# A change to a kernel

A Trainium2 kernel in raw Bass. Each change is traced through the code before it is run; then its result is given, and at the end why.

## The inputs

From the reference program:

~~~python
D_MODEL = 1024
BATCH = 1
SEQ = 512
DEPTH = 2
GRID_W = 64
CTX_LEN = 256
HEAD_DIM = 64
ROPE_BASE = 10000.0
EPS = 1e-6
NEG_INF = -1e30
ATTN_SCALE = HEAD_DIM ** -0.5
Q_BLOCK = 128
CHUNK = 128
A_GROUPS = 4
A_GROUP_DIM = 128
A_WIDTH = A_GROUPS * A_GROUP_DIM
B_HEADS = 4
B_QK_WIDTH = 2 * B_HEADS * HEAD_DIM
B_V_DIM = 2 * HEAD_DIM
B_V_WIDTH = B_HEADS * B_V_DIM
KV_START = 2 * A_WIDTH + B_QK_WIDTH
EVEN_IN = 2 * A_WIDTH + 2 * B_QK_WIDTH + B_V_WIDTH
EVEN_OUT = A_WIDTH + B_V_WIDTH
C_HEADS = 16
C_KV_HEADS = 4
C_GROUP = C_HEADS // C_KV_HEADS
WINDOW = 128
C_Q_WIDTH = C_HEADS * HEAD_DIM
C_KV_WIDTH = C_KV_HEADS * HEAD_DIM
C_IN = C_Q_WIDTH + 2 * C_KV_WIDTH
FFN_HIDDEN = ((8 * D_MODEL + 3 * 256 - 1) // (3 * 256)) * 256
N_EVEN = (DEPTH + 1) // 2
N_ODD = DEPTH // 2
ALPHA = (2 * DEPTH) ** 0.25
BETA = (8 * DEPTH) ** -0.25
LN_EPS = 1e-6
D_FF = ((math.ceil(8 * D_MODEL / 3) + 255) // 256) * 256
RWKV_HEAD = 64
D_A = 3 * D_MODEL // 4
H_A = D_A // RWKV_HEAD
def setup_inputs(seed=0):
    out = dict(first_inputs(seed))
    for name, value in second_inputs(seed + 1).items():
        if name != "x":
            out[name + "_2"] = value
    return out
def setup_inputs(seed=0):
    import zlib
    import numpy as np
    out = dict(_drawn_inputs(seed))
    spreads = {}
    factors = {'norm1_g': 8.0,
     'norm2_g': 6.718,
     'sgu_b': 3.604,
     'diff_lq1': 200.0,
     'diff_lk1': 4.423,
     'diff_lq2': 4.447,
     'diff_subln_g': 8.0,
     'odd_sink': 8.0,
     'final_g': 2.812,
     'ctx_2': 14.806,
     'ada_b_2': 5.44,
     'ev_w2_2': 8.0,
     'ev_a0_2': 8.0,
     'ev_a2_2': 6.339,
     'ev_k_k_2': 170.932,
     'ev_k_a_2': 6.936,
     'ev_r_k_2': 3.054,
     'ev_lnx_g_2': 200.0,
     'ev_lnx_b_2': 200.0,
     'ev_pool_scale_2': 37.187,
     'od_rpb_2': 64.0}
    for name, (base, spread) in spreads.items():
        noise = np.random.default_rng([zlib.crc32(name.encode()), seed]).standard_normal(out[name].shape)
        drawn = base * np.exp(spread * noise) if base else spread * noise
        out[name] = __import__('jax').numpy.asarray(drawn.astype(out[name].dtype))
    for name, factor in factors.items():
        out[name] = (out[name] * factor).astype(out[name].dtype)
    return out
~~~

## The kernel

This version passes the check below. Parts that the changes do not touch are left out, as marked.

~~~python
import math
from contextlib import ExitStack
import concourse.bass as bass
from concourse import mybir
F32 = mybir.dt.float32
F32R = mybir.dt.float32r
ALU = mybir.AluOpType
ACT = mybir.ActivationFunctionType
AX = mybir.AxisListType
P = 128
D = 1024
KC = D // P
LAT, CTX = 512, 256
TOK = LAT + CTX
HEAD = 64
# ... lines 16 to 20 left out
RING = 4
RING_SLOTS = 5
RING_FLOATS = 5632
EPS = 1e-6
GN_EPS = 64e-5
ALPHA = 4 ** 0.25
LAM_INIT = 0.8 - 0.6 * math.exp(-0.3 * 0)
SCALE = HEAD ** -0.5
RC = 64
NCH = TOK // RC
# ... lines 31 to 44 left out
PAIRCOL = {n: c for c, n in enumerate(["mu0r", "mu0k", "mu0v", "mu1r", "mu1k", "mu1v", "w0_0", "w0_1", "a0_0", "a0_1",
                                       "k_k", "k_a", "r_k", "lnx_g", "lnx_b"])}
NPAIR = len(PAIRCOL)
ROWCOL = {"lam": 0, "sink": 256, "sgu_b": 272}
NROWS = 784
class Stage:
    def __init__(self, k, name):
        self.k, self.name = k, name
# ... lines 53 to 59 left out
        self.block = self.stack.enter_context(k.nc.Block(f"{self.name}_{k.stage_no}", no_gpsimd_drain=True))
        k.stage_no += 1
        return self
    def sem(self, name):
        s = self.k.nc.alloc_semaphore(f"{self.name}_{self.k.stage_no}_{name}", num=self.ids.pop(0))
        self.mine.append(s)
        return s
    def sb(self, name, shape, dtype=F32):
        return self.k.tmp.enter_context(self.k.nc.sbuf_tensor(f"{self.name}_{self.k.stage_no}_{name}", shape, dtype))
    def clear_last(self, pool):
        if self.clear:
            pool.drain()
            pool.sem_clear(range(self.clear[0], self.clear[-1] + 1))
# ... lines 73 to 76 left out
class Feed:
    def __init__(self, k, plan, ring, name):
        self.plan, self.at = plan, 0
        self.ring = ring
        self.landed = [k.nc.alloc_semaphore(f"{name}_landed{s}") for s in range(RING_SLOTS)]
        self.used = [k.nc.alloc_semaphore(f"{name}_used{s}") for s in range(RING_SLOTS)]
        base = [0] * RING_SLOTS
        self.base = []
        for _, n, pattern in plan:
# ... lines 86 to 89 left out
        _, _, pattern = self.plan[stage]
        slot = pattern[j][0]
        before = self.base[stage][slot] + sum(1 for e in pattern[:j] if e[0] == slot)
        return slot, before, sum(1 for e in pattern if e[0] == slot)
    def issue(self, sp, stage, i, ahead=None, only=None):
        for j, (slot, src, mul, off) in enumerate(self.plan[stage][2]):
# ... lines 96 to 102 left out
            if mul is None:
                sp.dma_start(self.ring[:, slot, :], src).then_inc(self.landed[slot], 16)
# ... lines 105 to 107 left out
            sp.dma_start(self.ring[:, slot, 0:w], t).then_inc(self.landed[slot], 16)
    def program(self, sp, side=None):
        s = self.at
        n = self.plan[s][1]
        self.issue(sp, s, 0, ahead=False)
# ... lines 113 to 123 left out
    def wait(self, pe, i, j):
        slot, before, per = self.count(self.at, j)
        pe.wait_ge(self.landed[slot], 16 * per * i + 16 * (before + 1))
        return slot
    def done(self, matmul, j):
        matmul.then_inc(self.used[self.count(self.at, j)[0]], 1)
    def wait_done(self, eng, i, j):
# ... lines 131 to 143 stand in the diff
        feed = self.k.feed
        slot, before, per = feed.count(feed.at, j)
# ... lines 146 to 164 stand in the diff
        pairs = ((0, 0), (0, 1), (1, 0))
        for n, (a, b) in enumerate(pairs):
            mm = pe.matmul(dst, weights[a], values[b], start=first and n == 0, stop=last and n == 2)
        return mm
class VectorProducts:
    def __init__(self, k, st, names):
        self.k, self.names = k, names
        self.vec = st.sb("mod_vec", [P, KC, 32])
        self.zeroed, self.vec_ready = st.sem("mod_zeroed"), st.sem("mod_vec_ready")
    def scalar(self, act):
        act.wait_ge(self.zeroed, 1)
        for s, name in enumerate(self.names):
            ins = act.activation(self.vec[:, :, s], col(self.k, name, 0, KC), ACT.Silu)
        ins.then_inc(self.vec_ready, 1)
    def clear(self, dve):
        dve.memset(self.vec[:, :, :], 0.0).then_inc(self.zeroed, 1)
    def product(self, pe, acc, c, weights):
        q = c % 4
        return pe.matmul(acc[32 * q:32 * q + 32, :], self.vec[:, c, :], weights, start=c < 4, stop=c >= 4)
class ModulationProducts(VectorProducts):
    def __init__(self, k, st, names):
        super().__init__(k, st, names)
        self.pick4, self.pick = st.sb("mod_pick4", [P, 4, 2]), st.sb("mod_pick", [P, 2])
        self.pick_landed, self.pick_ready = st.sem("mod_pick_landed"), st.sem("mod_pick_ready")
    def load(self, sp):
        picked = self.k.io["ident"].rearrange("p (q r) -> p q r", q=4)[:, :, 0:2]
        sp.dma_start(self.pick4[:, :, :], picked).then_inc(self.pick_landed, 16)
    def vector(self, dve):
        self.clear(dve)
        self.add_picks(dve)
# ... lines 195 to 200 left out
    def turn(self, pe, bank, at, rows, n):
        return pe.matmul(bank[:, bass.ds(at, 2)], rows[:, n * P:(n + 1) * P], self.pick[:, :], start=True, stop=True)
class SideModulation:
    def __init__(self, k, st, names, groups=6 * D // 512, bank=6, at=0):
        self.k, self.groups = k, groups
        self.products = ModulationProducts(k, st, names)
        self.rows = st.sb("side_rows", [P, 512])
        self.rows_copied, self.turned = st.sem("side_rows_copied"), st.sem("side_turned")
        self.bank, self.acc = k.ps[:, bank, at:at + 8 * groups], k.ps[:, 7, :]
# ... lines 210 to 225 left out
    def turn(self, pe, group):
        pe.wait_ge(self.rows_copied, group + 1)
        if isinstance(group, int) and group == 0:
            pe.wait_ge(self.products.pick_ready, 1)
        for n in range(4):
            mm = self.products.turn(pe, self.bank, 8 * group + 2 * n, self.rows, n)
        mm.then_inc(self.turned, 1)
    def finish(self, dve, dst, bias):
        dve.wait_ge(self.turned, self.groups)
        both = self.bank.rearrange("p (n s) -> p n s", s=2)
        for s in range(2):
            dve.tensor_tensor(dst[:, :, s], both[:, :, s], bias, ALU.add)
def spans(tokens):
    return [(0, LAT, 0), (LAT, TOK, 1)] if tokens == TOK else [(0, LAT, 0)]
class K:
    pass
def program(nc, io, out):
    k = K()
    k.nc = nc
    k.io = io
    k.stage_no = 0
    with ExitStack() as ctx:
        def sb(name, shape):
            return ctx.enter_context(nc.sbuf_tensor(name, shape, F32))
        k.h = sb("h", [P, KC, TOK])
        k.ring_flat = sb("ring", [P, RING_FLOATS])
        k.ring = k.ring_flat[:, 0:RING_SLOTS * KC * P].rearrange("p (s w) -> p s w", s=RING_SLOTS)
        k.small = sb("small", [P, NSMALL])
        k.mod, k.mod_next = sb("mod_even", [P, 6 * KC, 2]), sb("mod_odd", [P, 6 * KC, 2])
        k.ones = sb("ones", [P, P])
# ... lines 256 to 262 stand in the diff
        k.column_mask = sb("column_mask", [P, 3, 32])
        k.pair_landed = nc.alloc_semaphore("pair_landed")
        k.bias_landed = [nc.alloc_semaphore(f"bias_landed{j}") for j in range(4)]
        k.feed = Feed(k, weight_plan(io), k.ring, "weights")
        k.side = Feed(k, side_plan(io), None, "side")
        first = max(s.num for s in k.side.used) + 1
        k.sem_pools = [range(first, first + 58), range(first + 58, first + 116)]
        k.padded = nc.dram_tensor("padded_bias", (16 * DR, PADW), F32).ap()
# ... lines 271 to 278 stand in the diff
            project_in(k, "diff_in", DIFF_WORK, 5, TOK, rope=True)
        with ExitStack() as k.tmp:
# ... lines 281 to 293 left out
        with mixer(k, True, TOK, lora=True):
# ... lines 295 to 300 left out
        project_out(k, TOK, 2, False, restore=True)
# ... lines 302 to 315 left out
class mixer:
    def __init__(self, k, split, mo_tokens, qkv=None, lora=False):
        self.k, self.split, self.mo_tokens, self.qkv, self.lora = k, split, mo_tokens, qkv, lora
    def __enter__(self):
# ... lines 320 to 328 left out
        if self.lora:
            wide = lambda name: k.mo_stack.enter_context(k.nc.sbuf_tensor(f"{name}{k.stage_no}", [P, 2, TOK], F32R))
            k.lora = (wide("lora_high"), wide("lora_low"), k.mo_stack.enter_context(k.nc.sbuf_tensor(f"lora_gate{k.stage_no}", [P, TOK], F32)))
# ... lines 332 to 334 left out
def open_mo(k, tokens):
    k.mo = k.mo_stack.enter_context(k.nc.sbuf_tensor(f"mo{k.stage_no}", [P, KC, tokens], F32))
class channel_mixer(mixer):
    def __init__(self, k, tokens):
        self.k, self.tokens = k, tokens
# ... lines 340 to 348 left out
        k.hn, k.cross = (highs[0], lows[0]), (highs[1], lows[1])
def stream_buffers(k, stack, split):
    new = lambda name, dt: stack.enter_context(k.nc.sbuf_tensor(f"{name}{k.stage_no}", [P, KC, TOK], dt))
    k.split = split
    k.hn = (new("hn_high", F32R), new("hn_low", F32R)) if split else new("hn", F32)
# ... lines 354 to 357 left out
WINDOW_WORK = [("key", [8], 0), ("key", [9], 1)] + [("q", [i], i) for i in range(8)] + [("v", [10, 11], 0)]
NEIGHBOUR_FEATURES = [(kind, [base + i], i) for i in range(8) for kind, base in (("q", 0), ("key", 8))]
NEIGHBOUR_WORK = (NEIGHBOUR_FEATURES[0:5] + [("v", [16, 17, 18, 19], 0)] + NEIGHBOUR_FEATURES[5:11] +
                  [("v", [20, 21, 22, 23], 4)] + NEIGHBOUR_FEATURES[11:16])
# ... lines 362 to 369 stand in the diff
        pairs = d[:, :, 0:(HALF - 1) * P].rearrange("(h q n) p (c w) -> h c q p n w", h=2, q=2, w=2 * P)
        singles = d.rearrange("(h n) p (c w) -> h c p n w", h=2, w=P)
# ... lines 372 to 376 left out
        source = {"g": lambda n: g[pair_chunk(n)], "u": lambda n: u[pair_chunk(n)],
                  "d": down}
# ... lines 379 to 386 stand in the diff
        out(io["odd_out"]), ffn(io["ffn_g1"], io["ffn_u1"], io["ffn_d1"]),
        ("lora", 1, [(n % 4, rw, 0, 18 + j) for n, j in enumerate(LORA_ORDER)]),
        ("rwkv_in", 1, [((1 + n) % RING, rw, 0, tile) for n, tile in enumerate(RWKV_TILES)]),
        out(io["ev_out"]), ffn(io["ffn_g2"], io["ffn_u2"], io["ffn_d2"]),
        ("neighbour", 1, [(j % RING, nw, 0, tile) for j, tile in enumerate(entry_tiles(NEIGHBOUR_WORK))]),
        out(io["od_out"]), ffn(io["ffn_g3"], io["ffn_u3"], io["ffn_d3"]),
    ]
def side_plan(io):
    late = ("late", 8, [(s, io["ada0"], 4, 16 + s) for s in range(SIDE)])
    return [late] + [("side", 1, [(s % 2, io[w], 0, s) for s in range(48)]) for w in ("ada1", "ada2", "ada3")]
def col(k, name, at=0, n=1):
    a = COL[name][0] + at
# ... lines 399 to 490 stand in the diff
    sp.wait_ge(k.bias_sem, 16)
# ... lines 492 to 503 left out
        mm = pe.matmul(k.ps[32 * i:32 * i + 32, bank, 0:q], k.ones[:, 0:32], values[:, q * i:q * (i + 1)], start=first, stop=last)
    return mm
class StreamSums:
    def __init__(self, k, st, tokens, bank, updated, base, squares=None, per=1):
        self.per = per
        self.k, self.tokens, self.bank, self.updated, self.base, self.sq = k, tokens, bank, updated, base, squares
        self.squared, self.summed = st.sem("stream_squared"), st.sem("stream_summed")
    def scalar(self, act, c):
        act.wait_ge(self.updated, self.base + self.per * (c + 1))
        if c >= len(self.sq):
            act.wait_ge(self.summed, c - len(self.sq) + 1)
        act.activation(self.sq[c % len(self.sq)], self.k.h[:, c, 0:self.tokens], ACT.Square).then_inc(self.squared, 1)
# ... lines 516 to 524 left out
    def __init__(self, k, st, tokens):
        self.k, self.n, self.q = k, tokens, tokens // 4
        self.pick, self.picks_ready = st.sb("pick", [P, 4, P], F32R), st.sem("picks_ready")
        self.factor = st.sb("factor", [P, self.q])
        self.high, self.low = st.sb("factor_high", [P, self.q], F32R), st.sb("factor_low", [P, self.q], F32R)
# ... lines 530 to 556 left out
class NormedStream:
    crosses = False
    def __init__(self, k, st, tokens, scale_at, shift_at, gain, offset=None, kept=False, context=False, by_columns=False,
                 squares=None, root_stays=False, rooted=False, bank=6, r=2, vectors=None):
        self.rooted = rooted
        self.k, self.tokens, self.normed = k, tokens, LAT if context else tokens
        self.scale_at, self.shift_at, self.gain, self.offset = scale_at, shift_at, gain, offset
        self.kept, self.context, self.by_columns = kept, context, by_columns
        self.sums = None if rooted else TokenSums(k, st, self.normed)
        if self.crosses:
            st.sb("norm_pad", [P, 2 * tokens - 4 * P - 3 * tokens // 4])
        self.sq = st.sb("norm_sq", [P, 4, tokens if self.crosses else TOK]) if squares is None else squares
# ... lines 569 to 572 left out
        self.bank, self.root = bank, region(k, r, self.normed)
        self.squared, self.summed = st.sem("norm_squared"), st.sem("norm_summed")
        self.var_ready, self.root_ready = st.sem("norm_var_ready"), st.sem("norm_root_ready")
        self.split_ready, self.spread, self.scaled = st.sem("norm_root_split"), st.sem("norm_root_spread"), st.sem("norm_stream_scaled")
        self.high_ready, self.low_ready, self.low_pool = st.sem("norm_stream_high"), st.sem("norm_stream_low"), st.sem("norm_low_pool")
        self.by_pool = () if by_columns else (2, 4, 6)
# ... lines 579 to 587 left out
    def load(self, sp):
        if self.context:
            sp.dma_start(self.k.h[:, :, LAT:TOK], self.k.io["ctx2"]).then_inc(self.landed, 16)
    def wait(self, pe, c):
        if c in self.by_pool:
            pe.wait_ge(self.low_pool, self.by_pool.index(c) + 1)
        else:
            pe.wait_ge(self.low_ready, c + 1 - sum(1 for e in self.by_pool if e < c))
    def after_split(self, pool):
        pool.wait_ge(self.split_ready, 1)
    def gpsimd(self, pool, only=None):
        k, n = self.k, self.tokens
        for c in self.by_pool if only is None else (only,):
            pool.wait_ge(self.high_ready, c + 1)
            pool.tensor_tensor(k.hn[1][:, c, 0:n], self.sq[:, c % 4, 0:n], k.hn[0][:, c, 0:n].bitcast(F32),
                               ALU.subtract).then_inc(self.low_pool, 1)
# ... lines 604 to 627 left out
    def roots(self, act):
        act.wait_ge(self.var_ready, 1)
        act.activation(self.sums.factor[:, :], self.sums.factor[:, :], ACT.Sqrt).then_inc(self.root_ready, 1)
    def high(self, act, chunks=range(KC)):
# ... lines 632 to 677 left out
        n, sums = self.normed, self.sums
# ... lines 679 to 694 left out
    def factor(self, dve, meanwhile=None):
        sums = self.sums
# ... lines 697 to 737 left out
    def keep(self, dve):
# ... lines 739 to 743 left out
        if self.context:
            ins = dve.tensor_scalar(k.h[:, :, n:TOK], k.h[:, :, n:TOK], ALPHA, None, ALU.mult)
        for c in range(KC if self.offset is not None else 0):
            ins = dve.tensor_scalar(k.h[:, c, 0:n], k.h[:, c, 0:n], self.keeps[:, 1, c:c + 1], None, ALU.add)
        ins.then_inc(self.keep_done, 1)
        dve.drain()
def rms_stream(k, st, tokens, which, layer, kind=NormedStream, **more):
    scale_at, shift_at, gain = (1, 0, "norm1") if which == "mixer" else (4, 3, "norm2")
    return kind(k, st, tokens, scale_at, shift_at, col(k, gain, layer * KC, KC), **more)
def layer_stream(k, st, tokens, which, n, kind=NormedStream, **more):
    scale_at, shift_at = (1, 0) if which == "mixer" else (4, 3)
    return kind(k, st, tokens, scale_at, shift_at, col(k, "ln_g", n * KC, KC), col(k, "ln_b", n * KC, KC), kept=True, **more)
def early_products(k, pe, norm, split, tiles):
    LAG = 2
    for step in range(KC + LAG * (len(tiles) - 1)):
        for low in range(2):
            if step < KC and low:
                norm.wait(pe, step)
            elif step < KC:
                pe.wait_ge(norm.high_ready, step + 1)
            for n, (e, dst, tokens) in enumerate(tiles):
                c = step - LAG * n
                if not 0 <= c < KC:
                    continue
                if c == 0 and low:
# ... lines 769 to 775 stand in the diff
                        pe.matmul(dst[:, a:b], split.low[:, slot, cols], values, start=False, stop=False)
                        mm = pe.matmul(dst[:, a:b], high, k.hn[1][:, c, a:b], start=False, stop=c == KC - 1)
                    else:
                        pe.matmul(dst[:, a:b], high, values, start=c == 0, stop=False)
                if c == KC - 1 and low:
                    mm.then_inc(split.products, 1)
def layer_norm(k, tokens, which, bank):
    with ExitStack() as k.tmp, Stage(k, "layernorm") as st:
        sums = TokenSums(k, st, tokens)
        sq = st.sb("sq", [P, 4, TOK])
        mean_split, mean_spread, centred = st.sem("mean_split"), st.sem("mean_spread"), st.sem("centred")
        squared, summed, var_ready, root_ready = st.sem("squared"), st.sem("summed"), st.sem("var_ready"), st.sem("root_ready")
        split_ready, spread, scaled = st.sem("split_ready"), st.sem("spread"), st.sem("scaled")
# ... lines 789 to 791 left out
        def _(pool):
            st.clear_last(pool)
        @st.block.tensor
        def _(pe):
            pe.wait_ge(mean_split, 1)
            sums.spread(pe, mean).then_inc(mean_spread, 1)
            for c in range(KC):
                pe.wait_ge(squared, c + 1)
                sums.add(pe, 1, sq[:, c % 4, 0:tokens], c == 0, c == KC - 1).then_inc(summed, 1)
            pe.wait_ge(split_ready, 1)
            sums.spread(pe, rstd).then_inc(spread, 1)
# ... lines 803 to 830 left out
def tile_products(k, pe, i, j, dst, src, tokens, split=None, chunks=range(KC), first=True, last=True, between=None):
    slot = split.wait(pe, i, j) if split else k.feed.wait(pe, i, j)
    for a, b, _ in spans(tokens):
# ... lines 834 to 849 left out
    for a, b, _ in spans(tokens):
# ... lines 851 to 854 left out
    for a, b, _ in spans(tokens):
# ... lines 856 to 859 left out
    slot = split.wait(pe, i, j)
# ... lines 861 to 870 left out
        cols = slice(c * P, (c + 1) * P)
        mm = split.products_of(pe, dst, (src[0][:, c, ts], src[1][:, c, ts]),
                               (split.high[:, slots, cols], split.low[:, slots, cols]), c == 0, c == KC - 1)
    return mm
def project_out(k, tokens, gate_at, squares, restore=False):
    with ExitStack() as k.tmp, Stage(k, "project") as st:
        split, table = Split(k, st, 2), st.sb("table", [P, 1])
        mixed = st.sb("mixed_high", [P, KC, tokens], F32R), st.sb("mixed_low", [P, KC, tokens], F32R)
        high_ready, low_ready = st.sem("mixed_high_ready"), st.sem("mixed_low_ready")
        updated, restored = st.sem("stream_updated"), st.sem("stream_restored")
        sq = st.sb("sq", [P, 2, tokens]) if squares else None
        sums = StreamSums(k, st, tokens, 6, updated, 0, [sq[:, 0, :], sq[:, 1, :]] if squares else None)
        @st.block.sync
        def _(sp):
            if restore:
                sp.dma_start(k.h[:, :, :], k.saved_h).then_inc(restored, 16)
            k.feed.program(sp)
        @st.block.gpsimd
        def _(pool):
            st.clear_last(pool)
            pool.wait_ge(low_ready, KC)
            for n in range(1, KC):
                split.write_low(pool, n // 4, n % 4)
# ... lines 894 to 952 left out
        ins = dve.scalar_tensor_tensor(out=hs, in0=region(k, r)[:, a:b], scalar=k.mod[:, bass.ds(n + gate_at * KC, 1), s],
                                       in1=hs, op0=ALU.mult, op1=ALU.add)
    return ins
class SideTurns:
    GROUPS = 6 * D // 512
    def __init__(self, k, st, names, bank):
        self.k = k
        self.products = VectorProducts(k, st, names)
        self.turned = st.sb("side_turned", [P, 512])
        self.parts = st.sb("side_parts", [P, 32 * self.GROUPS])
        self.acc_read = st.sem("side_acc_read")
        self.acc = k.ps[:, bank, :]
# ... lines 965 to 971 left out
        slot = side.wait(pe, 0, tile)
# ... lines 973 to 979 left out
        dst = self.parts[:, 32 * group:32 * group + 32].rearrange("p (b s) -> p b s", s=2)
# ... lines 981 to 1012 left out
OPERAND_AT = {name: e for e, name in enumerate(OPERANDS)}
# ... lines 1014 to 1034 left out
        row, cols = {"b11": (c, slice(0, h)), "t4": (c, slice(h, n)), "b21": (c + 4, slice(0, h)), "b22": (c + 4, slice(h, n))}[name]
# ... lines 1036 to 1076 left out
        high, low = (x[:, :, c, :] for x in self.k.cross)
# ... lines 1078 to 1082 left out
        high, low = (x[:, 0:4, self.half:self.tokens] for x in self.k.hn)
# ... lines 1084 to 1094 left out
    def __init__(self, k, st):
        self.k = k
        self.high, self.low = (st.sb(name, [P, self.SLOTS, 512], F32R) for name in ("high", "low"))
        self.sums = st.sb("sums", [P, 4, 512])
        self.products, self.high_ready, self.low_ready = st.sem("products"), st.sem("high_ready"), st.sem("low_ready")
        self.sums_ready = st.sem("sums_ready")
# ... lines 1101 to 1156 left out
    def wait(self, pe, e):
        pe.wait_ge(self.low_ready, e + 1)
        return e % self.SLOTS
# ... lines 1160 to 1226 left out
        def _(sp):
            if next_c:
                for tile in range(2):
                    side.issue(sp, side.at, 0, only=tile)
            feed.program(sp)
# ... lines 1232 to 1497 left out
            def multiply(n):
                dve.wait_ge(gated, n + 1)
                dve.tensor_tensor(gate(n), gate(n), upper[:, :], ALU.mult).then_inc(multiplied, 1)
# ... lines 1501 to 1576 left out
def project_in(k, name, work, slots, q_tokens, rope=False, more=None, stream=None):
    feed = k.feed
    T = TOK // P
# ... lines 1580 to 1593 left out
        def place(n):
            kind, _, i = work[n]
            return (k.q[:, i, :], q_tokens, SCALE) if kind == "q" else (k.key[:, i, :], TOK, 1.0)
# ... lines 1597 to 1716 left out
class PairAttention:
# ... lines 1718 to 1733 left out
    def load(self, sp):
        sp.dma_start(self.ident[:, :], self.k.io["ident"]).then_inc(self.ident_landed, 16)
# ... lines 1736 to 1809 left out
    def gpsimd(self, pool, n):
        pool.wait_ge(self.recip_ready, 2 * n + 2)
        probs = self.probs[:, n % 2, 1, self.lead:self.lead + self.steps[n]["n"]]
        pool.tensor_scalar(probs, probs, self.recip[:, n % 2, 1:2], None, ALU.mult).then_inc(self.probs_ready[1], 1)
    def scalar(self, act):
        steps = self.steps
        def exp(n, s):
# ... lines 1817 to 1819 left out
            width = self.lead + steps[n]["n"]
            act.activation(self.probs[:, n % 2, s, 0:width], self.scores[:, s, 0:width], ACT.Exp, bias=self.negmax[:, n % 2, s:s + 1], scale=-1.0,
                           accum_out=self.sums[:, n % 2, s:s + 1]).then_inc(self.exp_done, 1)
        def copy(n, s):
# ... lines 1824 to 1826 left out
            area = self.turn_area(n, s)
            act.activation(self.turned[:, n % 2, s, 0:P * len(steps[n]["blocks"])], area, ACT.Copy).then_inc(self.turned_ready, 1)
        for n in range(len(steps) + 2):
# ... lines 1830 to 1835 left out
            if 1 <= n <= len(steps):
                copy(n - 1, 0)
    def put_out(self, dve, pair, by_columns=False):
        dve.wait_ge(self.values_done, 4 * pair + 4)
        dst, src = self.k.mo[:, pair, :], self.out(pair)
# ... lines 1841 to 1855 stand in the diff
        landed = st.sem("constants_landed")
# ... lines 1857 to 1908 stand in the diff
        def _(act):
# ... lines 1910 to 1937 stand in the diff
                    dve.bn_stats(stats[:, t, g, :], v[:, t, g * P:(g + 1) * P])
                dve.drain()
                for g in range(G):
                    ins = dve.bn_aggr(mv[:, t, g, :], stats[:, t, g, :])
            ins.then_inc(var_ready, 1)
# ... lines 1943 to 1945 left out
            for g in range(G):
                for t in range(T):
                    part = v[:, t, g * P:(g + 1) * P]
                    ins = dve.tensor_scalar(part, part, mv[:, t, g, 0:1], rstd[:, t, g:g + 1], ALU.subtract, ALU.mult)
                ins.then_inc(normed, 1)
# ... lines 1951 to 1957 stand in the diff
                dve.drain()
                dve.wait_ge(u_ready, g + 1)
                dve.tensor_tensor(mo, mo, u[:, g, :], ALU.mult).then_inc(done, 1)
    feed.at += 1
def diff_attention(k):
    H, T = 4, TOK // P
    N = H * T
    FIRST = 2 * KC
    with Stage(k, "diff") as st:
# ... lines 1967 to 1970 left out
        rows, rows_landed = st.sb("rows", [P, 4 * HEAD]), st.sem("rows_landed")
        dots, lam, gain = st.sb("dots", [P, 2]), st.sb("lam", [P, 1]), st.sb("gain", [P, 1])
# ... lines 1973 to 1976 left out
        turned = st.sb("turned", [P, 2, TOK])
# ... lines 1978 to 1980 left out
        squares, scale = st.sb("squares", [P, N]), st.sb("scale", [P, N])
# ... lines 1982 to 2073 left out
            def copy(n):
                act.wait_ge(turn_done, n + 1)
                if n >= 2:
                    act.wait_ge(values_done, n - 1)
                act.activation(turned[:, n % 2, 0:units[n]["n"]], region(k, 2, units[n]["n"]), ACT.Copy).then_inc(turned_ready, 1)
# ... lines 2079 to 2167 left out
def window_attention(k):
    with Stage(k, "window") as st:
# ... lines 2170 to 2190 left out
        N = len(steps)
# ... lines 2192 to 2195 left out
        def _(sp):
            sp.dma_start(rows[:, :], k.io["rows"][ROWCOL["sink"]:ROWCOL["sink"] + 16].partition_broadcast(P)).then_inc(landed, 16)
            sp.dma_start(mask[:, :], k.io["window_mask"]).then_inc(landed, 16)
            att.load(sp)
        @st.block.gpsimd
        def _(pool):
            st.clear_last(pool)
            for n in range(N):
                att.gpsimd(pool, n)
        @st.block.tensor
        def _(pe):
            att.tensor(pe)
        @st.block.scalar
        def _(act):
            att.scalar(act)
# ... lines 2211 to 2305 left out
        def _(pe):
            att.tensor(pe)
        @st.block.scalar
        def _(act):
            att.scalar(act)
# ... lines 2311 to 2468 left out
    def __init__(self, k, st):
        self.k = k
        self.bones, self.pick = st.sb("bones", [P, P]), st.sb("pick", [P, 4, P])
        self.zeroed, self.landed = st.sem("pick_zeroed"), st.sem("bones_landed")
# ... lines 2473 to 2481 left out
    def wait(self, eng):
        eng.wait_ge(self.landed, 144)
# ... lines 2484 to 2696 left out
        def flat(t):
            return t.rearrange("p n c -> p (n c)")
# ... lines 2699 to 3454 left out
~~~

## The check

Each version is built for the chip and then run in the instruction-level simulator with its race detector on. The run must end, and the outputs must be finite and agree with the reference within bounds. A version can fail by a data race, a semaphore race, a deadlock, NaN or inf, wrong values, a read of memory that it has not written, or a refusal by the build. The simulator fills memory that was never written with NaN and refuses most reads of bytes that still belong to an earlier tile.

## Change 1, to the kernel above

~~~diff
--- before.py
+++ after.py
@@ -131,13 +131,15 @@
         slot, before, per = self.count(self.at, j)
         eng.wait_ge(self.used[slot], per * i + before + 1)
 class Split:
-    def __init__(self, k, st, slots, width=KC * P):
-        self.k, self.slots = k, slots
+    def __init__(self, k, st, slots, width=KC * P, places=None):
+        self.k, self.slots, self.places = k, slots, places
         self.high = st.sb("high", [P, slots, width], F32R)
         self.low = st.sb("low", [P, slots, width], F32R)
         self.products, self.high_ready = st.sem("products"), st.sem("high_ready")
     def start(self, pe):
         pe.sem_inc(self.products, self.slots)
+    def place(self, j):
+        return self.places[j] if self.places else j % self.slots
     def entry(self, i, j, base):
         return len(self.k.feed.plan[self.k.feed.at][2]) * i + base + j
     def write_high(self, act, i, j, base=0):
@@ -146,19 +148,19 @@
         w = feed.plan[feed.at][2][j][1].shape[2]
         act.wait_ge(feed.landed[slot], 16 * per * i + 16 * (before + 1))
         act.wait_ge(self.products, self.entry(i, j, base) + 1)
-        act.activation(self.high[:, j % self.slots, 0:w], feed.ring[:, slot, 0:w], ACT.Copy).then_inc(self.high_ready, 1)
+        act.activation(self.high[:, self.place(j), 0:w], feed.ring[:, slot, 0:w], ACT.Copy).then_inc(self.high_ready, 1)
     def write_low(self, pool, i, j, base=0):
         feed = self.k.feed
         slot, before, per = feed.count(feed.at, j)
         w = feed.plan[feed.at][2][j][1].shape[2]
         pool.wait_ge(self.high_ready, self.entry(i, j, base) + 1)
-        pool.tensor_tensor(self.low[:, j % self.slots, 0:w], feed.ring[:, slot, 0:w],
-                           self.high[:, j % self.slots, 0:w].bitcast(F32), ALU.subtract).then_inc(feed.used[slot], 1)
+        pool.tensor_tensor(self.low[:, self.place(j), 0:w], feed.ring[:, slot, 0:w],
+                           self.high[:, self.place(j), 0:w].bitcast(F32), ALU.subtract).then_inc(feed.used[slot], 1)
     def wait(self, pe, i, j):
         feed = self.k.feed
         slot, before, per = feed.count(feed.at, j)
         pe.wait_ge(feed.used[slot], per * i + before + 1)
-        return j % self.slots
+        return self.place(j)
     def wait_done(self, eng, i, j, base=0):
         eng.wait_ge(self.products, self.entry(i, j, base) + 1 + self.slots)
     def products_of(self, pe, dst, weights, values, first=True, last=True):
@@ -256,7 +258,6 @@
         k.eps = sb("eps", [P, 2])
         k.ps = ctx.enter_context(nc.psum_tensor("ps", [P, 8, 512], F32))
         k.psf = k.ps[:, :, :].rearrange("p b n -> p (b n)")
-        k.setup_sem = nc.alloc_semaphore("setup_sem")
         k.out_sem = nc.alloc_semaphore("out_sem")
         k.rows_sem = nc.alloc_semaphore("rows_sem")
         k.bias_sem, k.mask_sem = nc.alloc_semaphore("bias_sem"), nc.alloc_semaphore("mask_sem")
@@ -271,8 +272,6 @@
         k.saved_h = nc.dram_tensor("saved_h", (P, KC, TOK), F32).ap()
         k.mixed_pairs = nc.dram_tensor("mixed_pairs", (PAIRS, 4, P, TOK), F32).ap()
         k.bias_table = nc.dram_tensor("bias_table", (16, 2, 8, 8, 8, 32), F32).ap()
-        load_inputs(k)
-        modulation(k, "c", "cc", "ada_b")
         with mixer(k, True, TOK, (4, TOK, 4, 512)):
             with ExitStack() as k.tmp:
                 gating_mlp(k)
@@ -362,8 +361,6 @@
 LORA_ORDER = (3, 4, 0, 1, 2)
 RWKV_TILES = [6 * kind + i for i in range(PAIRS) for kind in (1, 0, 2)]
 def weight_plan(io):
-    def ada(w):
-        return ("modulation", 4, [(s, w, 4, s) for s in range(4)])
     def out(w):
         return ("project_out", 2, [(s, w, 4, s) for s in range(4)])
     def ffn(g, u, d):
@@ -379,8 +376,7 @@
         return ("feed", 1, [(j % RING_SLOTS, source[kind](n), None, 0) for j, (kind, n) in enumerate(FEED_TILES)])
     ew, ow, rw, nw = io["even_in"], io["odd_in"], io["ev_in"], io["od_in"]
     return [
-        ada(io["ada0"]),
-        ("gating", 1, [(j % RING, ew, 0, tile) for j, tile in enumerate((0, 4, 5, 6, 7, 1, 2, 3))]),
+        ("gating", 1, [(j % RING_SLOTS, ew, 0, tile) for j, tile in enumerate((0, 1, 2, 6, 7, 4, 5, 3))]),
         ("diff", 1, [(j % RING, ew, 0, tile) for j, tile in enumerate(entry_tiles(DIFF_WORK))]),
         out(io["even_out"]), ffn(io["ffn_g0"], io["ffn_u0"], io["ffn_d0"]),
         ("window", 1, [(j % RING, ow, 0, tile) for j, tile in enumerate(entry_tiles(WINDOW_WORK))]),
@@ -399,92 +395,12 @@
     return k.small[:, a:a + n]
 def region(k, r, n=TOK):
     return k.psf[:, 1024 * r:1024 * r + n]
-def load_inputs(k):
-    with Stage(k, "load") as st:
-        @st.block.sync
-        def _(sp):
-            for dst, src in ((k.small[:, :], k.io["small"]), (k.h[:, :, :], k.io["h0"])):
-                sp.dma_start(dst, src).then_inc(k.setup_sem, 16)
-            k.feed.issue(sp, 0, 0, ahead=True)
-            sp.wait_ge(k.setup_sem, 32)
-        @st.block.vector
-        def _(dve):
-            dve.memset(k.ones[:, :], 1.0)
-            dve.memset(k.eps[:, 0:1], EPS)
-            dve.memset(k.eps[:, 1:2], GN_EPS)
 def store(k, out):
     with Stage(k, "store") as st:
         @st.block.sync
         def _(sp):
             sp.dma_start(out, k.h[:, :, 0:LAT]).then_inc(k.out_sem, 16)
             sp.wait_ge(k.out_sem, 16)
-def modulation(k, c, cc, bias):
-    feed = k.feed
-    GROUPS = 4
-    with ExitStack() as k.tmp, Stage(k, "modulation") as st:
-        products = ModulationProducts(k, st, (c, cc))
-        rows = st.sb("rows", [P, 2, 512])
-        rows_copied, turned, group_read = st.sem("rows_copied"), st.sem("turned"), st.sem("group_read")
-        acc, outs = k.ps[:, 0:2, :], k.ps[:, 2, 0:8 * GROUPS]
-        norm = rms_stream(k, st, TOK, "mixer", 0, bank=5, r=3)
-        loaded = st.sem("stream_loaded")
-        sums = StreamSums(k, st, TOK, 5, loaded, 0, [norm.sq[:, c, :] for c in range(4)])
-        @st.block.sync
-        def _(sp):
-            products.load(sp)
-            feed.program(sp)
-        @st.block.gpsimd
-        def _(pool):
-            st.clear_last(pool)
-        @st.block.scalar
-        def _(act):
-            products.scalar(act)
-            act.sem_inc(loaded, KC)
-            for c in range(KC):
-                sums.scalar(act, c)
-            norm.scalar(act)
-        @st.block.tensor
-        def _(pe):
-            def turn(g):
-                pe.wait_ge(rows_copied, g + 1)
-                for n in range(4):
-                    mm = products.turn(pe, outs, 8 * g + 2 * n, rows[:, g % 2, :], n)
-                mm.then_inc(turned, 1)
-            pe.wait_ge(products.vec_ready, 1)
-            for g in range(GROUPS):
-                if g >= 2:
-                    pe.wait_ge(rows_copied, g - 1)
-                for j in range(RING):
-                    slot = feed.wait(pe, g, j)
-                    for c_ in range(KC):
-                        mm = products.product(pe, acc[:, g % 2, j * P:(j + 1) * P], c_, k.ring[:, slot, c_ * P:(c_ + 1) * P])
-                    feed.done(mm, j)
-                if g == 1:
-                    pe.wait_ge(products.pick_ready, 1)
-                if g > 0:
-                    turn(g - 1)
-                if g < 2:
-                    for c_ in range(4 * g, 4 * g + 4):
-                        sums.tensor(pe, c_)
-                elif g == 2:
-                    norm.tensor(pe)
-            turn(GROUPS - 1)
-        @st.block.vector
-        def _(dve):
-            products.vector(dve)
-            for g in range(GROUPS):
-                feed.wait_done(dve, g, RING - 1)
-                if g >= 2:
-                    dve.wait_ge(turned, g - 1)
-                dve.tensor_copy(rows[:, g % 2, :], acc[:, g % 2, :]).then_inc(rows_copied, 1)
-                if g == 1:
-                    dve.wait_ge(sums.summed, KC)
-                    norm.factor(dve)
-            dve.wait_ge(turned, GROUPS)
-            both = outs.rearrange("p (n s) -> p n s", s=2)
-            for s in range(2):
-                dve.tensor_tensor(k.mod[:, 0:4 * GROUPS, s], both[:, :, s], col(k, bias, 0, 4 * GROUPS), ALU.add)
-    feed.at += 1
 def pad_bias(k, sp, zeros):
     sp.dma_start(k.padded.rearrange("(p r) c -> p r c", p=120),
                  zeros[0:120, 0:PADW].unsqueeze(1).to_broadcast([120, 2, PADW])).then_inc(k.bias_sem, 16)
@@ -769,7 +685,7 @@
                     split.wait(pe, 0, e)
                 elif c == 0:
                     pe.wait_ge(split.high_ready, e + 1)
-                slot, cols = e % split.slots, slice(c * P, (c + 1) * P)
+                slot, cols = split.place(e), slice(c * P, (c + 1) * P)
                 for a, b, _ in spans(tokens):
                     high, values = split.high[:, slot, cols], k.hn[0][:, c, a:b]
                     if low:
@@ -1841,15 +1757,73 @@
         if by_columns:
             dst, src = by_groups(dst), src.rearrange("p (j r c) -> p j r c", r=8, c=8)
         dve.tensor_copy(dst, src).then_inc(self.out_read, 1)
+class FirstModulation:
+    def __init__(self, k, st):
+        self.k = k
+        self.products = ModulationProducts(k, st, ("c", "cc"))
+        self.small_landed = st.sem("small_landed")
+        self.landed = [st.sem(f"ada_landed{c}") for c in range(KC)]
+        self.read = st.sem("ada_columns_read")
+        self.multiplied, self.rows_copied, self.turned = st.sem("ada_multiplied"), st.sem("ada_rows_copied"), st.sem("ada_turned")
+        self.rows = st.sb("ada_rows", [P, 2, 2 * P])
+        flat = lambda x: x.rearrange("p c t -> p (c t)")
+        wide = [flat(k.mo[:, 4:8, :]), flat(k.q[:, :, :]), flat(k.key[:, :, :]), flat(k.v[:, :, :])]
+        places = [w[:, n * D:(n + 1) * D] for w in wide for n in range(3)]
+        self.tiles = places[0:3] + [k.ring[:, slot, :] for slot in range(2, RING_SLOTS)] + places[3:] + places[0:1]
+    def load(self, sp, c):
+        if c == KC - 1:
+            sp.wait_ge(self.multiplied, 1)
+        for j in range(2):
+            sp.dma_start(self.tiles[2 * c + j], self.k.io["ada0"][8 * j + c]).then_inc(self.landed[c], 16)
+    def area(self, c):
+        return self.k.ps[:, 2 + c % 2, 0:2 * P]
+    def columns(self, c, j):
+        return self.k.ps[:, 2 + c % 2, 2 * P + 2 * j:2 * P + 2 * j + 2]
+    def multiply(self, pe, c):
+        if c == 0:
+            pe.wait_ge(self.products.vec_ready, 1)
+        if c >= 2:
+            pe.wait_ge(self.read, c - 1)
+        pe.wait_ge(self.landed[c], 32)
+        for j in range(2):
+            for n in range(KC):
+                mm = self.products.product(pe, self.area(c)[:, j * P:(j + 1) * P], n, self.tiles[2 * c + j][:, n * P:(n + 1) * P])
+        mm.then_inc(self.multiplied, 1)
+    def copy(self, act, c):
+        act.wait_ge(self.multiplied, c + 1)
+        if c >= 2:
+            act.wait_ge(self.turned, c - 1)
+        act.activation(self.rows[:, c % 2, :], self.area(c), ACT.Copy).then_inc(self.rows_copied, 1)
+    def turn(self, pe, c):
+        if c == 0:
+            pe.wait_ge(self.products.pick_ready, 1)
+        pe.wait_ge(self.rows_copied, c + 1)
+        for j in range(2):
+            mm = pe.matmul(self.columns(c, j), self.rows[:, c % 2, j * P:(j + 1) * P], self.products.pick[:, :], start=True, stop=True)
+        mm.then_inc(self.turned, 1)
+    def finish(self, dve, c, gains, gain):
+        k = self.k
+        dve.wait_ge(self.turned, c + 1)
+        for j in range(2):
+            ins = dve.tensor_scalar(k.mod[:, KC * j + c, :], self.columns(c, j), col(k, "ada_b", KC * j + c), None, ALU.add)
+        ins.then_inc(self.read, 1)
+        dve.drain()
+        dve.tensor_scalar(gains[:, c, :], k.mod[:, KC + c, :], 1.0, gain[:, c:c + 1], ALU.add, ALU.mult)
+        dve.drain()
 def gating_mlp(k):
     nc, feed = k.nc, k.feed
     T, G = TOK // P, 4
     with Stage(k, "gating") as st:
-        split = Split(k, st, 5)
-        norm = rms_stream(k, st, TOK, "mixer", 0, rooted=True, r=3, squares=k.mo[:, 0:4, :])
+        split = Split(k, st, 5, places=(0, 1, 4, 2, 3, 0, 1, 4))
+        mod = FirstModulation(k, st)
+        norm = rms_stream(k, st, TOK, "mixer", 0, bank=3, r=0, squares=k.mo[:, 0:4, :])
+        norm.by_pool, norm.shifts = (), k.mod[:, 0:KC, :]
+        h_landed = [st.sem(f"h_landed{n}") for n in range(4)]
+        ones_ready, loaded = st.sem("ones_ready"), st.sem("stream_loaded")
+        sums = StreamSums(k, st, TOK, 3, loaded, 0, [norm.sq[:, c, :] for c in range(4)])
         u, v = k.q, k.v
         wst = st.sb("wst", [P, G, P])
-        rows = st.sb("rows", [P, NROWS])
+        rows = mod.rows[:, :, :].rearrange("p a n -> p (a n)")
         stats = st.sb("stats", [P, T, G, 6])
         mv = st.sb("mv", [P, T, G, 2])
         rstd = st.sb("rstd", [P, T, G])
@@ -1857,52 +1831,86 @@
         u_ready, v_done, v_ready = st.sem("u_ready"), st.sem("v_done"), st.sem("v_ready")
         var_ready, root_ready = st.sem("var_ready"), st.sem("root_ready")
         normed, mixed, done = st.sem("normed"), st.sem("mixed"), st.sem("gated")
-        ENTRY = (0, 5, 6, 7)
-        U_REGION, MIX_REGION = (2, 3, 2, 3), (0, 1, 0, 1)
+        ENTRY = (0, 1, 2, 7)
+        U_REGION, MIX_REGION, V_BANK = (2, 3, 1, 3), (0, 1, 0, 1), (0, 1, 4, 5)
         @st.block.sync
         def _(sp):
+            sp.dma_start(k.small[:, :], k.io["small"]).then_inc(mod.small_landed, 16)
+            for e in range(2):
+                feed.issue(sp, 0, 0, only=e)
+            mod.products.load(sp)
+            for n in range(4):
+                sp.dma_start(k.h[:, 2 * n:2 * n + 2, :], k.io["h0"][:, 2 * n:2 * n + 2, :]).then_inc(h_landed[n], 16)
+            for c in range(KC):
+                mod.load(sp, c)
+            sp.wait_ge(mod.multiplied, 3)
+            for e in range(2, 8):
+                feed.issue(sp, 0, 0, only=e)
             sp.dma_start(wst[:, :, :], k.io["sgu_wt"]).then_inc(landed, 16)
-            sp.dma_start(rows[:, :], k.io["rows"].partition_broadcast(P)).then_inc(landed, 16)
-            feed.program(sp)
+            sp.wait_ge(mod.turned, KC)
+            sp.dma_start(rows, k.io["rows"][ROWCOL["sgu_b"]:NROWS].partition_broadcast(P)).then_inc(landed, 16)
+            feed.issue(sp, 1, 0, ahead=True)
         @st.block.gpsimd
         def _(pool):
-            st.clear_last(pool)
-            for e in range(2):
-                split.write_low(pool, 0, e)
-            for e, c in zip((2, 3, 4), norm.by_pool):
-                norm.gpsimd(pool, c)
-                split.write_low(pool, 0, e)
-            for e in range(5, 8):
+            for e in (0, 1, 7):
                 split.write_low(pool, 0, e)
         @st.block.tensor
         def _(pe):
-            def gates(g):
-                if g >= 2:
-                    pe.wait_ge(u_ready, g - 1)
-                tile_products(k, pe, 0, ENTRY[g], region(k, U_REGION[g]), k.hn, TOK, split)
+            def tile_step(n, c):
+                slot, cols, dst = split.place(ENTRY[n]), slice(c * P, (c + 1) * P), region(k, U_REGION[n])
+                pe.wait_ge(norm.high_ready, c + 1)
+                if c == 0:
+                    split.wait(pe, 0, ENTRY[n])
+                for a, b, _ in spans(TOK):
+                    high, values = split.high[:, slot, cols], k.hn[0][:, c, a:b]
+                    pe.matmul(dst[:, a:b], high, values, start=c == 0, stop=False)
+                    pe.matmul(dst[:, a:b], split.low[:, slot, cols], values, start=False, stop=False)
+                norm.wait(pe, c)
+                for a, b, _ in spans(TOK):
+                    mm = pe.matmul(dst[:, a:b], split.high[:, slot, cols], k.hn[1][:, c, a:b], start=False, stop=c == KC - 1)
+                if c == KC - 1:
+                    mm.then_inc(split.products, 1)
             def mix(g):
                 pe.wait_ge(normed, g + 1)
+                if g == 1:
+                    pe.wait_ge(u_ready, 3)
                 if g >= 2:
                     pe.wait_ge(done, g - 1)
                 for t in range(T):
                     mm = pe.matmul(region(k, MIX_REGION[g])[:, t * P:(t + 1) * P], v[:, t, g * P:(g + 1) * P], wst[:, g, :],
                                    start=True, stop=True)
                 mm.then_inc(mixed, 1)
+            def first_mixes():
+                pe.wait_ge(landed, 32)
+                mix(0)
+                mix(1)
             split.start(pe)
-            early_products(k, pe, norm, split, [(ENTRY[0], region(k, U_REGION[0]), TOK)])
-            for e in range(1, 5):
+            pe.wait_ge(ones_ready, 1)
+            for c in range(KC):
+                sums.tensor(pe, c)
+            for step in range(KC + 4):
+                if step < KC:
+                    mod.multiply(pe, step)
+                if step == 0:
+                    norm.tensor(pe)
+                if 0 <= step - 2 < KC:
+                    tile_step(0, step - 2)
+                if step < KC:
+                    mod.turn(pe, step)
+                if 0 <= step - 4 < KC:
+                    tile_step(1, step - 4)
+            tile_products(k, pe, 0, ENTRY[2], region(k, U_REGION[2]), k.hn, TOK, split)
+            for e in range(3, 7):
                 split.wait(pe, 0, e)
             for t in range(T):
+                if t == 2:
+                    pe.wait_ge(u_ready, 1)
                 if t >= 4:
                     pe.wait_ge(v_ready, t - 3)
-                wide_token_products(k, pe, k.ps[:, t % 4, :], k.hn, t, slice(1, 5), split).then_inc(v_done, 1)
+                wide_token_products(k, pe, k.ps[:, V_BANK[t % 4], :], k.hn, t, slice(0, 4), split).then_inc(v_done, 1)
             pe.sem_inc(split.products, 4)
-            gates(1)
-            gates(2)
-            pe.wait_ge(landed, 32)
-            mix(0)
-            mix(1)
-            gates(3)
+            pe.wait_ge(u_ready, 2)
+            tile_products(k, pe, 0, ENTRY[3], region(k, U_REGION[3]), k.hn, TOK, split, between=first_mixes)
             mix(2)
             mix(3)
         @st.block.scalar
@@ -1910,28 +1918,56 @@
             def gelu_u(g):
                 split.wait_done(act, 0, ENTRY[g])
                 act.activation(u[:, g, :], region(k, U_REGION[g]), ACT.Gelu).then_inc(u_ready, 1)
+            act.wait_ge(mod.small_landed, 16)
+            mod.products.scalar(act)
+            act.wait_ge(ones_ready, 1)
+            norm.sums.build(act)
             for e in range(2):
                 split.write_high(act, 0, e)
-            norm.high(act, range(0, 4))
-            for e in range(2, 4):
+            act.sem_inc(loaded, KC)
+            for c in range(KC):
+                if c % 2 == 0:
+                    act.wait_ge(h_landed[c // 2], 16)
+                sums.scalar(act, c)
+            norm.roots(act)
+            mod.copy(act, 0)
+            for c in range(KC):
+                if c + 1 < KC:
+                    mod.copy(act, c + 1)
+                else:
+                    split.write_high(act, 0, 2)
+                norm.high(act, (c,))
+            for e in range(3, 7):
                 split.write_high(act, 0, e)
-            norm.high(act, range(4, KC))
-            split.write_high(act, 0, 4)
-            split.wait_done(act, 0, 0)
-            split.write_high(act, 0, 5)
-            gelu_u(0)
+            for g in range(3):
+                gelu_u(g)
+            split.write_high(act, 0, 7)
             for t in range(T):
                 act.wait_ge(v_done, t + 1)
-                act.activation(v[:, t, :], k.ps[:, t % 4, :], ACT.Gelu).then_inc(v_ready, 1)
-            for e in (6, 7):
-                split.write_high(act, 0, e)
+                act.activation(v[:, t, :], k.ps[:, V_BANK[t % 4], :], ACT.Gelu).then_inc(v_ready, 1)
             act.wait_ge(var_ready, 1)
             act.activation(rstd[:, :, :], mv[:, :, :, 1], ACT.Sqrt, bias=k.eps[:, 0:1]).then_inc(root_ready, 1)
-            for g in range(1, G):
-                gelu_u(g)
+            gelu_u(3)
         @st.block.vector
         def _(dve):
-            norm.vector(dve)
+            dve.memset(k.ones[:, :], 1.0)
+            dve.memset(k.eps[:, 0:1], EPS)
+            dve.memset(k.eps[:, 1:2], GN_EPS).then_inc(ones_ready, 1)
+            mod.products.vector(dve)
+            dve.wait_ge(mod.small_landed, 16)
+            for n in range(4):
+                dve.wait_ge(h_landed[n], 16)
+            dve.wait_ge(sums.summed, KC)
+            norm.factor(dve)
+            dve.wait_ge(norm.spread, 1)
+            for c in range(KC):
+                mod.finish(dve, c, norm.gains, norm.gain)
+                norm.scale(dve, c)
+                if c:
+                    norm.low(dve, c - 1)
+            norm.low(dve, KC - 1)
+            for e in range(2, 7):
+                split.write_low(dve, 0, e)
             for t in range(T):
                 dve.wait_ge(v_ready, t + 1)
                 for g in range(G):
@@ -1951,7 +1987,7 @@
             dve.wait_ge(landed, 32)
             for g in range(G):
                 dve.wait_ge(mixed, g + 1)
-                bias = rows[:, ROWCOL["sgu_b"] + g * P:ROWCOL["sgu_b"] + (g + 1) * P]
+                bias = rows[:, g * P:(g + 1) * P]
                 mo = k.mo[:, g, :]
                 dve.tensor_tensor(mo.rearrange("p (t c) -> p t c", t=T), region(k, MIX_REGION[g]).rearrange("p (t c) -> p t c", t=T),
                                   bias.unsqueeze(1).to_broadcast([P, T, P]), ALU.add)
~~~

### Trace

1. Hunks in order.
   - `Split` gains `places`, and `place(j)` replaces `j % self.slots` in four places and in `early_products`.
   - `setup_sem`, `load_inputs`, `modulation` and the `ada` plan stage go. Gating becomes plan stage 0 with tiles (0,1,2,6,7,4,5,3) on five ring slots.
   - `FirstModulation` adds 16 weight tiles in `k.mo[:, 4:8]`, ring slots 2 to 4, `q`, `key` and `v`, PSUM banks 2 and 3, and new semaphores.
   - `gating_mlp` gets new SP, Pool, PE, ACT and DVE programs, new regions and `V_BANK`. `rows` becomes an alias of `mod.rows`.

2. Places. Entries 0..7 map to 0,1,4,2,3,0,1,4. V entries 3,4,5,6 hold tiles 6,7,4,5 in places 2,3,0,1, so `slice(0, 4)` reads tiles 4,5,6,7 in order. U entries (0,1,2,7) hold tiles 0,1,2,3. Entries that reuse a place: 5 after 0, 6 after 1, 7 after 2. `write_high` waits `products` at 6, 7 and 8 for these. `start` gives 5, and PE finishes entries 0, 1, 2 in that order, so each wait names the right reader. `gelu_u` waits 6, 7, 8, 13, and 5+3+4+1 = 13. Could the sequencer's `sem_inc(..., 4)` meet a wait for 8 early? It follows a wait for `v_ready` 2, which ACT increments only after `gelu_u(2)`. No.

3. Tile storage. `mo[:, 4:8]` is 4*768 = 3072 floats, three tiles; the same 3072 is needed of `q`, `key` and `v`, whose opening line passes `(4, TOK, 4, 512)`. That gives 12 places: 3 + 3 ring + 9 + 1 = 16. Chunk c uses tiles 2c and 2c+1. Tile 15 reuses tile 0's bytes; `load` at c = 7 waits `multiplied` 1, after both tiles of chunk 0. Ring slots 2, 3, 4 are tiles 3, 4, 5, read in chunks 1 and 2; SP waits `multiplied` 3 before `feed.issue` of entry 2. Each `landed[c]` takes two DMAs and is waited at 32, the full count. Old group g, column j used ada tile 4g+j for mod row 4g+j; `ada0[8*j + c]` to `k.mod[:, KC*j + c]` agrees.

4. Can the wide tiles be overwritten while read? `u[:, 0, :]` is written after `products` 6, at PE step 9, past multiply 7. `v` is written after `v_done`. `mo[:, 0:4]` holds squares and does not meet `mo[:, 4:8]`.

5. Setup moved into the stage. `k.ones` is awaited by PE and ACT through `ones_ready`. ACT and DVE wait `small_landed` 16; ACT waits `h_landed[c // 2]`, DVE all four. `rows` is loaded after `mod.turned` 8, so the last PE read of `mod.rows` is over, and ACT's copies precede those turns. Its slice 272:784 is 512 floats, the alias's size.

6. PSUM sums. `sums` and `norm` use bank 3, and PE writes chunk 1's area there. PE passes `norm.tensor` at step 0 before that; `factor` presumably reads bank 3 before the split that `norm.tensor` awaits, but those bodies are left out. The removed stage used the same pair of calls in that order. The root goes to region 0, banks 0 and 1.

7. Banks 2 and 3 by chunk.
   - c = 0: multiply writes bank 2, ACT copies after `multiplied` 1, PE turns after `rows_copied` 1, DVE reads after `turned` 1.
   - c = 2 waits `read` 1, which follows that DVE read.
   - c = 7 waits `read` 6, the finish of chunk 5 in the same bank.

   `turn` with `start=True` clears written bits of its bank, but the area's sums are complete by then. Within `multiply`, j = 1 starts after j = 0's eight products ended. The Trainium skill's page on PSUM says `first_mm` clears bits and not data, so j = 0's results stay.

8. Later banks. U region 2 is banks 4, 5; region 3 is 6, 7. Entry 2 goes into region 1, banks 2, 3; PE first waits `used[2]`, incremented by DVE after `finish(7)`. V goes to 0, 1, 4, 5: banks 0, 1 held the root, last read by `scale(7)`, before the `high_ready` 8 that PE awaited; t = 2 waits `u_ready` 1 for bank 4; t = 4 waits `v_ready` 1. Entry 7 goes to region 3 after `u_ready` 2. `mix(1)` in region 1 waits `u_ready` 3; `mix(0)` follows all V reads through `normed`. Mixes 2 and 3 wait `done` 1 and 2.

9. Deadlock in the interleaving. PE step s runs multiply(s), tile 0 chunk s-2, turn(s), tile 1 chunk s-4. At s = 4, multiply(4) needs finish(2). Tile chunk 2 needs high(2), behind copy(3), whose multiply is done. It also needs low(2), in DVE iteration 3, whose finish(3) needs turn(3), already issued at step 3. At s = 7 the same holds with 5 and 6. At the end ACT's `write_high(0, 2)` needs only a DMA gated by `multiplied` 3. SP's entry 7 waits `used[2]`, DVE's entry 2, which needs nothing that SP issues later. `first_mixes` needs `normed`, behind ACT's `rstd`, which comes before `gelu_u(3)`. No cycle appears.

10. Squares. `norm.scale(0)` overwrites square slot 0 after `summed` 8. Slot 0 again at c = 4: `low(0)` ran in iteration 1. With `by_pool = ()` `wait` counts `low_ready` c+1, and DVE supplies all eight. `used` is incremented by Pool for entries 0, 1, 7 and DVE for 2..6; slot 0's second DMA waits the first increment, assuming the left-out lines of `issue` wait as `count` indicates. `finish` drains after `k.mod` and after `gains`.

11. Removed `clear_last`. Gating is now the first stage, so no earlier stage's ids need clearing; `diff` still comes next. Its prefetch is now `feed.issue(sp, 1, 0, ahead=True)`.

12. Space, bytes per partition: h 24576, ring 22528, mod pair 768, ones 512, mask 384, hn 49152, mo 24576, q/key/v 36864, split 40960, wst 2048, statistics 864. Sum 203232. New: mod_vec 1024, picks 40, ada_rows 2048, TokenSums 2048 + 2304. Total 210696; `rows` of 3136 goes. About 208 KiB, some 212,800 bytes, can be used, leaving about 2,100 for `small`, `eps`, `gains` and the rest; the size of `small` is left out. Tight, and no overflow is shown.

13. New operands. DVE's `write_low` has two SBUF inputs starting at partition 0, the same quadrant. `finish` reads a single PSUM tensor with an SBUF scalar. ACT copies PSUM to SBUF.

14. Weighing. No fault follows from the printed lines. The riskiest new access is the bank 2/3 reuse by `multiply`, closed by `pe.wait_ge(self.read, c - 1)`. The ring reuse is closed by `sp.wait_ge(mod.multiplied, 3)`. Remaining doubt lies in SBUF space and the unseen `NormedStream` bodies. The forecast is a pass.

Verdict before the run: it passes the check (chance of passing: 77 in 100).

### Result

The version passed the check. It also gave the right result on a Trainium2 chip.

## Why change 1 passed

A near version failed with a data race:

~~~text
PsumBankConflict: PSUM bank conflict (core 0): PE WRITE(ps) and the earlier DVE READ(ps) both use PSUM bank 3, partitions 0-31, and nothing orders them: the earlier instruction is DVE instruction #13 and engine PE is only synchronized with DVE instructions through #11.
Prior Instruction I-901 : DVE TensorScalarPtr out=[dt.float32@mod_even_set+16:[[96, 128], [1, 2]]] in=[dt.float32@ps_set+1794:[[4096, 128], [1, 2]], dt.float32@small_set+40:[[337, 128], [1, 1]]] op0=AluOpType.add reverse0=False op1=AluOpType.bypass reverse1=False apply_transpose=False is_tensor_scalar_addr=False is_scalar_tensor_tensor=False is_tensor_tensor_scan=False negate_second_output=False 
[cut]
~~~

From that version to this one:

~~~diff
--- before.py
+++ after.py
@@ -1764,4 +1764,5 @@
         self.small_landed = st.sem("small_landed")
         self.landed = [st.sem(f"ada_landed{c}") for c in range(KC)]
+        self.read = st.sem("ada_columns_read")
         self.multiplied, self.rows_copied, self.turned = st.sem("ada_multiplied"), st.sem("ada_rows_copied"), st.sem("ada_turned")
         self.rows = st.sb("ada_rows", [P, 2, 2 * P])
@@ -1770,5 +1771,4 @@
         places = [w[:, n * D:(n + 1) * D] for w in wide for n in range(3)]
         self.tiles = places[0:3] + [k.ring[:, slot, :] for slot in range(2, RING_SLOTS)] + places[3:] + places[0:1]
-        self.acc, self.outs = k.ps[:, 2, :], k.ps[:, 3, 256:256 + 4 * KC]
     def load(self, sp, c):
         if c == KC - 1:
@@ -1777,10 +1777,12 @@
             sp.dma_start(self.tiles[2 * c + j], self.k.io["ada0"][8 * j + c]).then_inc(self.landed[c], 16)
     def area(self, c):
-        return self.acc[:, 2 * P * (c % 2):2 * P * (c % 2 + 1)]
+        return self.k.ps[:, 2 + c % 2, 0:2 * P]
+    def columns(self, c, j):
+        return self.k.ps[:, 2 + c % 2, 2 * P + 2 * j:2 * P + 2 * j + 2]
     def multiply(self, pe, c):
         if c == 0:
             pe.wait_ge(self.products.vec_ready, 1)
         if c >= 2:
-            pe.wait_ge(self.rows_copied, c - 1)
+            pe.wait_ge(self.read, c - 1)
         pe.wait_ge(self.landed[c], 32)
         for j in range(2):
@@ -1798,5 +1800,5 @@
         pe.wait_ge(self.rows_copied, c + 1)
         for j in range(2):
-            mm = self.products.turn(pe, self.outs, 4 * c + 2 * j, self.rows[:, c % 2, :], j)
+            mm = pe.matmul(self.columns(c, j), self.rows[:, c % 2, j * P:(j + 1) * P], self.products.pick[:, :], start=True, stop=True)
         mm.then_inc(self.turned, 1)
     def finish(self, dve, c, gains, gain):
@@ -1804,6 +1806,6 @@
         dve.wait_ge(self.turned, c + 1)
         for j in range(2):
-            dve.tensor_scalar(k.mod[:, KC * j + c, :], self.outs[:, 4 * c + 2 * j:4 * c + 2 * j + 2],
-                              col(k, "ada_b", KC * j + c), None, ALU.add)
+            ins = dve.tensor_scalar(k.mod[:, KC * j + c, :], self.columns(c, j), col(k, "ada_b", KC * j + c), None, ALU.add)
+        ins.then_inc(self.read, 1)
         dve.drain()
         dve.tensor_scalar(gains[:, c, :], k.mod[:, KC + c, :], 1.0, gain[:, c:c + 1], ALU.add, ALU.mult)
~~~

It most easily breaks where DVE reads turned columns from a PSUM bank that PE soon writes again.

In the near version every chunk's columns went to `self.outs = k.ps[:, 3, 256:256 + 4 * KC]`, and no wait in `turn` or `multiply` was for DVE's read of them; the reuse wait in `multiply` was on `rows_copied`, which ACT increments. The message's DVE input offset 1794 is 3*512 + 258, so bank 3, column 258, and its output offset 16 is mod row 8. That is `finish` of chunk 0, j = 1. The PE write is not printed in full; it is likely `turn` of chunk 1, at columns 260 to 263 of the same bank. Disjoint columns do not help: the message counts bank and partitions, and the Trainium skill's PSUM page gives the same bank-and-quadrant rule.

Here `columns(c, j)` lies in bank `2 + c % 2`, beside that chunk's area, so the next turn writes the other bank. In the chunk loop the bank returns to PE only at chunk c + 2, whose `multiply` first does `pe.wait_ge(self.read, c - 1)`; `finish` supplies this through `ins.then_inc(self.read, 1)`. Chunk 2 waits for 1, after chunk 0's read; chunk 7 waits for 6, after chunk 5's. Within a chunk, `multiplied`, `rows_copied` and `turned` order PE, ACT, PE and DVE.

The trace in hindsight. The forecast was right. Step 7 decided it, and step 14 named the wait that closes the bank reuse.

Step 6 used "presumably" for the bank 3 read in `factor`. Steps 8 and 10 rested on the left-out bodies of `scale` and `low`, and step 10 also on those of `issue`. Step 12's total, 210696 of about 212,800 bytes, recounts correctly, with about 2,100 left. The message's stride puts `small` at 337 floats, 1348 bytes, which fits beside `eps`, 8 bytes. The built and passing run settles the doubts about space and the unseen bodies for the simulator; the correct chip result is separate evidence.

To carry over. When a pipelined loop puts small PSUM results in a bank that a matmul engine rewrites, check for each bank, not for each column range, that the next write there waits, directly or through other engines, for an increment that shows the read complete.
